# A change to a kernel

A Trainium2 kernel in Tile. Each change is traced through the code before it is run; then its result is given, and at the end why.

## The inputs

From the reference program:

~~~python
D_MODEL = 1024
BATCH = 1
SEQ = 4096
DEPTH = 1
HEAD_DIM = 64
SB_HEADS = 8
SW_HEADS = 8
SW_KV_HEADS = 2
SB_WIDTH = SB_HEADS * HEAD_DIM
SW_WIDTH = SW_HEADS * HEAD_DIM
SW_KV_WIDTH = SW_KV_HEADS * HEAD_DIM
MIX_WIDTH = SB_WIDTH + SW_WIDTH
WINDOW = 128
BLOCK = 128
RMS_EPS = 1e-6
NEG_INF = -1e30
IN_SPLIT_SIZES = (SB_WIDTH, SB_WIDTH, SB_WIDTH, SB_WIDTH, SW_WIDTH, SW_KV_WIDTH, SW_KV_WIDTH, SW_WIDTH)
IN_WIDTH = 4 * SB_WIDTH + 2 * SW_WIDTH + 2 * SW_KV_WIDTH
kernel_name = "hymba_stickbreak_swa_sink_adaln"
_drawn_inputs = setup_inputs
def setup_inputs(seed: int = 0) -> dict:
    key = jax.random.key(seed)
    ks = jax.random.split(key, 11)
    D = D_MODEL
    x = jax.random.normal(ks[0], (BATCH, SEQ, D), jnp.float32)
    c = jax.random.normal(ks[1], (BATCH, D), jnp.float32)
    w_ada = jax.random.normal(ks[2], (DEPTH, D, 3 * D), jnp.float32) * (0.5 * D ** -0.5)
    b_ada = jax.random.normal(ks[3], (DEPTH, 3 * D), jnp.float32) * 0.01
    norm_g = 1.0 + 0.01 * jax.random.normal(ks[4], (DEPTH, D), jnp.float32)
    w_in = jax.random.normal(ks[5], (DEPTH, D, IN_WIDTH), jnp.float32) * (D ** -0.5)
    sinks = jax.random.normal(ks[6], (DEPTH, SW_HEADS), jnp.float32) * 0.5
    w_out = jax.random.normal(ks[7], (DEPTH, MIX_WIDTH, D), jnp.float32) * (MIX_WIDTH ** -0.5)
    final_g = 1.0 + 0.01 * jax.random.normal(ks[8], (D,), jnp.float32)
    return {"x": x, "c": c, "w_ada": w_ada, "b_ada": b_ada, "norm_g": norm_g,
            "w_in": w_in, "sinks": sinks, "w_out": w_out, "final_g": final_g}
def setup_inputs(seed=0):
    import zlib
    import numpy as np
    out = dict(_drawn_inputs(seed))
    spreads = {}
    factors = {'b_ada': 8.0, 'norm_g': 8.0, 'sinks': 200.0, 'final_g': 200.0}
    for name, (base, spread) in spreads.items():
        noise = np.random.default_rng([zlib.crc32(name.encode()), seed]).standard_normal(out[name].shape)
        drawn = base * np.exp(spread * noise) if base else spread * noise
        out[name] = __import__('jax').numpy.asarray(drawn.astype(out[name].dtype))
    for name, factor in factors.items():
        out[name] = (out[name] * factor).astype(out[name].dtype)
    return out
~~~

## The kernel

This version passes the check below. Parts that the changes do not touch are left out, as marked.

~~~python
from contextlib import ExitStack
import concourse.bass as bass
import concourse.tile as tile
from concourse import mybir
from concourse._compat import with_exitstack
F32 = mybir.dt.float32
F16 = mybir.dt.float16
BF16 = mybir.dt.bfloat16
I32 = mybir.dt.int32
AF = mybir.ActivationFunctionType
ALU = mybir.AluOpType
PSUM = bass.MemoryType.PSUM
DRAM = bass.MemoryType.DRAM
D = 1024
KD = D // 128
NCH = 26
SBQ, SBK, SBV, SBG, SWQ, SWK, SWV, SWG = 0, 4, 8, 12, 16, 20, 21, 22
T = 512
NB = T // 128
EPS = 1e-6
HS = 16.0
WS = 1024.0
PROJ = 1.0 / (HS * WS)
# ... lines 24 to 29 stand in the diff
        self.tc, self.nc = tc, tc.nc
        self.x, self.c, self.w_ada, self.b_ada, self.norm_g = x[0], c, w_ada[0], b_ada, norm_g
        self.w_in, self.sinks, self.w_out, self.final_g, self.out = w_in[0], sinks, w_out[0], final_g, out[0]
# ... lines 33 to 35 left out
    def open_const(self, ctx):
# ... lines 37 to 39 left out
        d = ctx.enter_context(tc.tile_pool(name="dram", bufs=1, space=DRAM))
        self.wsc = [d.tile([128, KD, 2, 128], F16, name=f"wsc{i}") for i in range(NCH)]
# ... lines 42 to 48 stand in the diff
        self.s16 = p.tile([128, KD], F32, name="s16")
        self.sink = p.tile([128, 8], F32, name="sink")
        self.nsink = p.tile([128, 8], F32, name="nsink")
        self.mh = p.tile([128, 1], F32, name="mh")
        self.alive = p.tile([128, 4], F32, name="alive")
# ... lines 54 to 60 stand in the diff
    def mm(self):
        return self.P["mm"].tile([128, 512], F32, tag="mm", name="mm")
    def setup_small(self):
        nc = self.nc
        P = self.P
# ... lines 66 to 70 left out
        nc.gpsimd.affine_select(out=self.ident, in_=self.ident, pattern=[[-1, 128]],
                                compare_op=ALU.not_equal, fill=1.0, base=0, channel_multiplier=1)
        nc.vector.memset(self.mh, -0.5)
        nc.vector.memset(self.alive, 0.0)
        ps = self.mm()
        nc.tensor.transpose(ps[:, 0:40], rows[:, :], self.ident[0:40, 0:40])
        col = self.const.tile([128, 40], F32, name="col")
        nc.vector.tensor_copy(col, ps[:, 0:40])
        cond = self.const.tile([128, KD], F32, name="cond")
# ... lines 80 to 106 stand in the diff
        nc.vector.tensor_scalar(out=self.nsink, in0=self.sink, scalar1=-1.0, scalar2=None, op0=ALU.mult)
# ... lines 108 to 119 stand in the diff
                                fill=0.0, base=-128, channel_multiplier=-1)
# ... lines 121 to 143 stand in the diff
        nc.sync.dma_start(out=st, in_=self.w_in[:, c * 128:(c + 1) * 128].rearrange("(k p) n -> p k n", p=128))
        nc.scalar.activation(dst[:, :, 0, :], st, AF.Copy, scale=WS)
        nc.vector.scalar_tensor_tensor(out=dst[:, :, 1, :], in0=st, scalar=WS, in1=dst[:, :, 0, :],
                                       op0=ALU.mult, op1=ALU.subtract)
        nc.sync.dma_start(out=self.wsc[c][:], in_=dst)
    def w_prefetch(self, s, c):
        nc = self.nc
        t = self.P["w"].tile([128, KD, 2, 128], F16, tag="w", name="w")
        if self.wfirst and s == 0:
            self.split_chunk(c, t)
# ... lines 154 to 159 stand in the diff
        self.split_chunk(SWV, self.wv[:, :, :, 512:640])
    def rinv(self, ssq):
        nc = self.nc
        r = self.P["sm"].tile([128, 1], F32, tag="r", name="r")
# ... lines 164 to 189 stand in the diff
            for j in range(2):
                for i in range(2):
                    kk = k + j
                    nc.tensor.transpose(ps[:, j * 256 + i * 128: j * 256 + (i + 1) * 128],
                                        st[2 * g + i][:, kk * 128:(kk + 1) * 128], self.ident)
            h = self.P["h32"].tile([128, 2, 256], F32, tag="h32", name="h32")
            for j in range(2):
                kk = k + j
                nc.scalar.activation(h[:, j, :], ps[:, j * 256:(j + 1) * 256], AF.Identity,
                                     bias=self.s16[:, kk:kk + 1], scale=self.a16[:, kk:kk + 1])
# ... lines 200 to 210 stand in the diff
        items = []
        def part(k0):
            if k0 == 0:
                st["ps"] = self.mm()
                self.advance_w()
            w, hT, ps = self.wq[(s, c)], self.hT[s], st["ps"]
            for k in range(k0, k0 + 2):
                for i, (a, b) in enumerate(PASSES):
                    nc.tensor.matmul(out=ps, lhsT=w[:, k, a, :], rhs=hT[:, k, b, :],
                                     start=(k == 0 and i == 0), stop=(k == KD - 1 and i == 2))
            if k0 == KD - 2:
                evac(ps)
                del self.wq[(s, c)]
# ... lines 224 to 292 stand in the diff
        P = self.P
        sw = pair >= 4
        kkey = (s, 4) if sw else (s, pair)
        kt, q = self.k[kkey], self.q[(s, pair)]
        kp = self.kp[4 if sw else pair]
        z = P["z"].tile([128, 4, 256], F32, tag="z", name="z")
        for h in range(2):
# ... lines 300 to 319 stand in the diff
            nc.scalar.activation(nb, z, AF.Sigmoid, scale=-0.125)
            nc.scalar.activation(be, z, AF.Sigmoid, scale=0.125)
            nc.gpsimd.affine_select(out=be[:, :, 128:256], in_=be[:, :, 128:256], pattern=[[0, 4], [-1, 128]],
                                    compare_op=ALU.is_ge, fill=0.0, base=-1, channel_multiplier=1)
            d1 = self.d1.rearrange("p u n -> p (u n)")[:, ::-1]
            nbf = nb.rearrange("p u n -> p (u n)")[:, ::-1]
            nc.vector.tensor_tensor_scan(out=nbf, data0=nbf, data1=d1, initial=1.0, op0=ALU.mult, op1=ALU.max)
            if self.general:
                nc.vector.tensor_copy(self.carry[:, 2 * g:2 * g + 2, 2 * pair:2 * pair + 2].rearrange("p i h -> p h i"),
                                      nb[:, :, 0].rearrange("p (h i) -> p h i", i=2))
# ... lines 330 to 336 stand in the diff
            nm = P["sm"].tile([128, 4], F32, tag="nm", name="nm")
            sm = P["sm"].tile([128, 4], F32, tag="smm", name="smm")
            es = P["sm"].tile([128, 4], F32, tag="es", name="es")
            h0 = (pair - 4) * 2
            first = (s == 0 and g == 0 and not self.general)
            for u in range(4):
# ... lines 343 to 350 stand in the diff
                if c0:
                    nc.gpsimd.memset(p[:, u, 0:128], 0.0)
                nc.scalar.activation(p[:, u, c0:256], sp[:, u, c0:256], AF.Exp, scale=-1.0, bias=nm[:, u:u + 1],
                                     accum_out=sm[:, u:u + 1])
# ... lines 355 to 357 left out
            nc.scalar.activation(es, es, AF.Exp)
            nc.vector.tensor_tensor(out=sm, in0=sm, in1=es, op=ALU.add)
            nc.vector.reciprocal(sm, sm)
# ... lines 361 to 383 stand in the diff
            v = self.v[vb]
            for i, (a, e) in enumerate(PASSES):
# ... lines 386 to 390 left out
        cols = slice(g * 256, (g + 1) * 256)
# ... lines 392 to 395 left out
    def gate(self, s, pair, g, pv):
        nc = self.nc
        if g == 0:
            self.yT[(s, pair)] = self.P["yT"].tile([128, 2, T], F16, tag="yT", name="yT")
        y = self.yT[(s, pair)]
        cols = slice(g * 256, (g + 1) * 256)
        y32 = self.P["y32"].tile([128, 256], F32, tag="y32", name="y32")
        nc.vector.tensor_tensor(out=y32, in0=pv, in1=self.g[(s, pair)][:, cols], op=ALU.mult)
        nc.vector.tensor_copy(y[:, 0, cols], y32)
        nc.gpsimd.tensor_tensor(out=y[:, 1, cols], in0=y32, in1=y[:, 0, cols], op=ALU.subtract)
    def o_items(self, s, tb, row0):
        nc = self.nc
        st = {}
        items = []
        rows = bass.ds(row0 + tb * 128, 128)
        def part(n, m0):
            if n == 0 and m0 == 0:
                st["x"] = self.f32t()
                nc.sync.dma_start(out=st["x"], in_=self.x[rows, :])
            if m0 == 0:
                st["ps"] = self.mm()
            ps = st["ps"]
            for m in range(m0, m0 + 2):
                y = self.yT[(s, m)]
                for i, (a, b) in enumerate(PASSES):
                    nc.tensor.matmul(out=ps, lhsT=y[:, a, tb * 128:(tb + 1) * 128],
                                     rhs=self.wo[:, m, b, n * 512:(n + 1) * 512],
                                     start=(m == 0 and i == 0), stop=(m == 7 and i == 2))
            if m0 == 6:
                xt = st["x"]
                sl = slice(n * 512, (n + 1) * 512)
# ... lines 427 to 436 stand in the diff
            for m0 in range(0, 8, 2):
                items.append((1300.0, lambda n=n, m0=m0: part(n, m0)))
        return items
    def advance_w(self):
        if self.wpos < len(self.worder):
            s, c = self.worder[self.wpos]
            self.wpos += 1
            self.w_prefetch(s, c)
    def main(self):
# ... lines 446 to 471 stand in the diff
        self.groups = []
        def add(items, after=-1):
            for ns, f in items:
                fill.append((ns, f, after))
        def pair_groups(s, pair):
            for g in range(2):
                self.groups.append((len(fill), s, pair, g))
# ... lines 479 to 547 stand in the diff
            while done_s3[0] < after or (t < nt and due[t] <= start[i] and ready(t, i)):
                run_tick(t)
# ... lines 550 to 554 left out
    def reach_flag(self):
        nc = self.nc
        m = self.P["sm"].tile([128, 1], F32, tag="ssq", name="am")
        nc.vector.tensor_reduce(out=m, in_=self.alive, op=ALU.max, axis=mybir.AxisListType.X)
        ps = self.mm()
        nc.tensor.transpose(ps[0:1, 0:128], m, self.ident)
        nc.vector.tensor_reduce(out=m[0:1], in_=ps[0:1, 0:128], op=ALU.max, axis=mybir.AxisListType.X)
        self.flag = self.const.tile([1, 1], I32, name="flag")
        nc.vector.tensor_scalar(out=self.flag, in0=m[0:1], scalar1=0.0, scalar2=None, op0=ALU.is_gt)
# ... lines 564 to 579 stand in the diff
            d1 = P["d1"].tile([128, 4, 129], F32, tag="d1", name="d1o")
            zz = z[:, 4 * e:4 * e + 4, :]
            cr = self.carry[:, qb, 4 * e:4 * e + 4]
# ... lines 583 to 586 left out
            nc.scalar.activation(be, zz, AF.Sigmoid, scale=0.125)
            nbf = nb.rearrange("p u n -> p (u n)")[:, ::-1]
            d1f = d1.rearrange("p u n -> p (u n)")[:, ::-1]
# ... lines 590 to 600 stand in the diff
                for h in range(2):
# ... lines 602 to 605 left out
        nc.vector.tensor_tensor(out=acc, in0=pv, in1=acc, op=ALU.add)
    def run_general(self, ctx):
# ... lines 608 to 634 stand in the diff
        with tc.For_i(0, NS, 1) as s:
            self.hT, self.q, self.k, self.g, self.v, self.yT, self.wq = {}, {}, {}, {}, {}, {}, {}
            self.worder, self.wpos = [], 0
            row0 = s * T
            def chunk(c, evac):
                self.w_prefetch("G", c)
                run(self.chunk_items("G", c, evac))
            def attend(pair):
# ... lines 643 to 653 stand in the diff
            chunk(SWK, self.evac_k("G", 4, "ksw"))
# ... lines 655 to 658 left out
            for p in range(4):
                chunk(SBK + p, self.evac_k("G", p, "ksb"))
# ... lines 661 to 669 stand in the diff
            with tc.For_i(0, s * NB + 2, 1) as jj:
                for qb in range(NB):
                    idx = nc.s_assert_within(s * NB - jj + (qb + 1), 0, NS * NB + 2,
                                             skip_runtime_bounds_check_because="jj is at most s * NB + 1")
                    self.older(qb, idx)
            for p in range(4):
                for g in range(2):
                    self.gate("G", p, g, self.acc[:, p, g * 256:(g + 1) * 256])
            for tb in range(NB):
# ... lines 679 to 689 stand in the diff
        kn.open_work(wctx, "", BUFS)
# ... lines 691 to 700 stand in the diff
    import concourse.bacc as _bacc
# ... lines 702 to 704 left out
    for name in _INS:
        a = _np.ascontiguousarray(inputs[name])
        arrays[f"in_{name}_dram"] = a
        args.append(nc.dram_tensor(f"in_{name}_dram", a.shape, mybir.dt.from_np(a.dtype), kind="ExternalInput").ap())
    args.append(nc.dram_tensor("out_0_dram", tuple(inputs["x"].shape), F32, kind="ExternalOutput").ap())
# ... lines 710 to 713 left out
~~~

## The check

Each version is built for the chip and then run in the instruction-level simulator with its race detector on. The run must end, and the outputs must be finite and agree with the reference within bounds. A version can fail by a data race, a semaphore race, a deadlock, NaN or inf, wrong values, a read of memory that it has not written, or a refusal by the build. The simulator fills memory that was never written with NaN and refuses most reads of bytes that still belong to an earlier tile. Tile gives a tile its slot at its first write; tiles of one tag take their slots in the order in which the code first writes them, while other ready work may be reordered; a deadlock over slots is found when the kernel is built.

## Change 1, to the kernel above

~~~diff
--- before.py
+++ after.py
@@ -24,6 +24,7 @@
 YS = 1.0 / 16.0
 OUTS = 1.0 / (YS * WS)
 NEG = -1e30
+TICK = 5200.0
 PASSES = ((0, 0), (0, 1), (1, 0))
 class Kern:
     def __init__(self, tc, x, c, w_ada, b_ada, norm_g, w_in, sinks, w_out, final_g, out):
@@ -42,7 +43,7 @@
         self.ident = p.tile([128, 128], F32, name="ident")
         self.wo = p.tile([128, KD, 2, D], F16, name="wo")
         self.wv = p.tile([128, KD, 2, 640], F16, name="wv")
-        self.bias = p.tile([128, 8, 256], BF16, name="bias")
+        self.bias = p.tile([128, 256], BF16, name="bias")
         self.d1 = p.tile([128, 4, 256], BF16, name="d1")
         self.fg = p.tile([128, D], F32, name="fg")
         self.a16 = p.tile([128, KD], F32, name="a16")
@@ -54,7 +55,7 @@
     def open_work(self, ctx, sfx, bufs):
         self.P = {}
         for nm, n in bufs.items():
-            kw = dict(space=PSUM) if nm in ("mm", "z", "wt", "pv") else {}
+            kw = dict(space=PSUM) if nm in ("mm", "z", "pv") else {}
             self.P[nm] = ctx.enter_context(self.tc.tile_pool(name=nm + sfx, bufs=n, **kw))
     def f32t(self):
         return self.P["f"].tile([128, D], F32, tag="f", name="f")
@@ -80,27 +81,53 @@
         nc.scalar.activation(cond, col[:, 0:8], AF.Sigmoid)
         nc.vector.tensor_tensor(out=cond, in0=cond, in1=col[:, 0:8], op=ALU.mult)
         self.col, self.cond = col, cond
-    def setup_mod(self, which):
-        nc = self.nc
+    def mod_load(self, which, j, st):
+        c0 = which * D + j * 128
+        self.nc.sync.dma_start(out=st, in_=self.w_ada[:, c0:c0 + 128].rearrange("(k p) n -> p k n", p=128))
+    def mod_mm(self, ps, j, st):
+        for k in range(KD):
+            self.nc.tensor.matmul(out=ps[:, j:j + 1], lhsT=st[:, k, :], rhs=self.cond[:, k:k + 1],
+                                  start=(k == 0), stop=(k == KD - 1))
+    def mod_add(self, which, ps):
         mod = self.const.tile([128, KD], F32, name=f"mod{which}")
+        o = 16 + which * KD
+        self.nc.vector.tensor_tensor(out=mod, in0=ps[:, 0:KD], in1=self.col[:, o:o + KD], op=ALU.add)
+        return mod
+    def setup_x0(self):
+        nc = self.nc
+        stage = self.wo.rearrange("p m e n -> p m (e n)").bitcast(F32).rearrange("p m (k n) -> p m k n", n=128)
+        xs = [self.x_load(self.x[b * 128:(b + 1) * 128, :]) for b in range(2)]
+        for j in range(KD):
+            self.mod_load(1, j, stage[:, j])
+        xs += [self.x_load(self.x[b * 128:(b + 1) * 128, :]) for b in range(2, NB)]
+        xT = self.P["hT"].tile([128, KD, T], F32, tag="hT", name="xT")
+        for t in xs:
+            self.x_norm(t)
+        for k in range(KD):
+            ps = self.mm()
+            for b in range(NB):
+                nc.tensor.transpose(ps[:, b * 128:(b + 1) * 128], xs[b][:, k * 128:(k + 1) * 128], self.ident)
+            nc.vector.tensor_copy(xT[:, k, :], ps)
         ps = self.P["pv"].tile([128, 512], F32, tag="pv", name="modps")
         for j in range(KD):
-            st = self.f32t().rearrange("p (k n) -> p k n", n=128)
-            c0 = which * D + j * 128
-            nc.sync.dma_start(out=st, in_=self.w_ada[:, c0:c0 + 128].rearrange("(k p) n -> p k n", p=128))
-            for k in range(KD):
-                nc.tensor.matmul(out=ps[:, j:j + 1], lhsT=st[:, k, :], rhs=self.cond[:, k:k + 1],
-                                 start=(k == 0), stop=(k == KD - 1))
-        o = 16 + which * KD
-        nc.vector.tensor_tensor(out=mod, in0=ps[:, 0:KD], in1=self.col[:, o:o + KD], op=ALU.add)
-        return mod
-    def setup_ah(self):
-        nc = self.nc
-        scale = self.setup_mod(1)
+            self.mod_mm(ps, j, stage[:, j])
+        scale = self.mod_add(1, ps)
         nc.vector.tensor_scalar(out=self.a16, in0=scale, scalar1=1.0, scalar2=HS, op0=ALU.add, op1=ALU.mult)
         nc.vector.tensor_tensor(out=self.a16, in0=self.a16, in1=self.col[:, 8:16], op=ALU.mult)
-        shift = self.setup_mod(0)
+        for j in range(KD):
+            self.mod_load(0, j, stage[:, j])
+        ps = self.P["pv"].tile([128, 512], F32, tag="pv", name="modps")
+        for j in range(KD):
+            self.mod_mm(ps, j, stage[:, j])
+        shift = self.mod_add(0, ps)
         nc.vector.tensor_scalar(out=self.s16, in0=shift, scalar1=HS, scalar2=None, op0=ALU.mult)
+        self.advance_w()
+        hT = self.hT[0] = self.P["hT"].tile([128, KD, 2, T], F16, tag="hT", name="hT")
+        for k in range(KD):
+            nc.scalar.activation(xT[:, k, :], xT[:, k, :], AF.Identity, bias=self.s16[:, k:k + 1],
+                                 scale=self.a16[:, k:k + 1])
+            nc.vector.tensor_copy(hT[:, k, 0, :], xT[:, k, :])
+            nc.vector.tensor_tensor(out=hT[:, k, 1, :], in0=xT[:, k, :], in1=hT[:, k, 0, :], op=ALU.subtract)
     def setup_masks(self):
         nc = self.nc
         nc.sync.dma_start(out=self.sink, in_=self.sinks.to_broadcast([128, 8]))
@@ -108,12 +135,10 @@
         rel = self.P["y32"].tile([128, 256], F32, tag="y32", name="rel")
         nc.gpsimd.iota(rel, pattern=[[-1, 256]], base=128, channel_multiplier=1,
                        allow_small_or_imprecise_dtypes=True)
-        for h in range(8):
-            nc.vector.tensor_scalar(out=self.bias[:, h, :], in0=rel, scalar1=-8.0 * 2.0 ** -(h + 1), scalar2=None,
-                                    op0=ALU.mult)
-        nc.gpsimd.affine_select(out=self.bias, in_=self.bias, pattern=[[0, 8], [-1, 256]], compare_op=ALU.is_ge,
+        nc.vector.tensor_scalar(out=self.bias, in0=rel, scalar1=-1.0, scalar2=None, op0=ALU.mult)
+        nc.gpsimd.affine_select(out=self.bias, in_=self.bias, pattern=[[-1, 256]], compare_op=ALU.is_ge,
                                 fill=NEG, base=128, channel_multiplier=1)
-        nc.gpsimd.affine_select(out=self.bias, in_=self.bias, pattern=[[0, 8], [1, 256]], compare_op=ALU.is_ge,
+        nc.gpsimd.affine_select(out=self.bias, in_=self.bias, pattern=[[1, 256]], compare_op=ALU.is_ge,
                                 fill=NEG, base=-1, channel_multiplier=-1)
         nc.gpsimd.memset(self.d1, 1.0)
         nc.gpsimd.affine_select(out=self.d1, in_=self.d1, pattern=[[0, 4], [1, 256]], compare_op=ALU.is_ge,
@@ -121,23 +146,41 @@
     def setup_wo_items(self):
         nc = self.nc
         st = {}
-        def gate():
-            gate = self.setup_mod(2)
-            gb = self.f32t()
-            for k in range(KD):
-                gc = self.P["h32"].tile([128, 128], F32, tag="h32", name="gc")
-                nc.vector.tensor_copy(gc, gate[:, k:k + 1].to_broadcast([128, 128]))
-                ps = self.P["pv"].tile([128, 512], F32, tag="pv", name="gps")
-                nc.tensor.matmul(out=ps[:, 0:128], lhsT=gc, rhs=self.ident, start=True, stop=True)
-                nc.vector.tensor_copy(gb[:, k * 128:(k + 1) * 128], ps[:, 0:128])
-            st["gb"] = gb
-        def wo(m):
-            t = self.f32t()
-            nc.sync.dma_start(out=t, in_=self.w_out[m * 128:(m + 1) * 128, :])
+        def view(t):
+            return t.rearrange("p (k n) -> p k n", n=128)
+        def load(i):
+            if i >= 2 * KD:
+                return
+            t = st[i] = self.f32t()
+            if i < KD:
+                self.mod_load(2, i, view(t))
+            else:
+                nc.sync.dma_start(out=t, in_=self.w_out[(i - KD) * 128:(i - KD + 1) * 128, :])
+        def gates(i):
+            if i == 0:
+                st["ps"] = self.P["pv"].tile([128, 512], F32, tag="pv", name="modps")
+            self.mod_mm(st["ps"], i, view(st.pop(i)))
+            if i == KD - 1:
+                gate = self.mod_add(2, st["ps"])
+                gb = st["gb"] = self.f32t()
+                for k in range(KD):
+                    gc = self.P["y32"].tile([128, 128], F32, tag="y32", name="gc")
+                    nc.vector.tensor_copy(gc, gate[:, k:k + 1].to_broadcast([128, 128]))
+                    ps = self.P["pv"].tile([128, 512], F32, tag="pv", name="gps")
+                    nc.tensor.matmul(out=ps[:, 0:128], lhsT=gc, rhs=self.ident, start=True, stop=True)
+                    nc.vector.tensor_copy(gb[:, k * 128:(k + 1) * 128], ps[:, 0:128])
+        def wo(i):
+            t = st.pop(i)
+            m = i - KD
             nc.vector.scalar_tensor_tensor(out=t, in0=t, scalar=WS, in1=st["gb"], op0=ALU.mult, op1=ALU.mult)
             nc.scalar.activation(self.wo[:, m, 0, :], t, AF.Copy)
             nc.vector.tensor_tensor(out=self.wo[:, m, 1, :], in0=t, in1=self.wo[:, m, 0, :], op=ALU.subtract)
-        return [(0.0, gate)] + [(0.0, lambda m=m: wo(m)) for m in range(KD)]
+        def first():
+            load(0)
+        def step(i):
+            load(i + 1)
+            gates(i) if i < KD else wo(i)
+        return [(0.0, first)] + [(0.0, lambda i=i: step(i)) for i in range(2 * KD)]
     def split_chunk(self, c, dst):
         nc = self.nc
         st = self.f32t().rearrange("p (k n) -> p k n", n=128)
@@ -154,6 +197,8 @@
         else:
             nc.sync.dma_start(out=t, in_=self.wsc[c][:])
         self.wq[(s, c)] = t
+    def load_fg(self):
+        self.nc.sync.dma_start(out=self.fg, in_=self.final_g.unsqueeze(0).to_broadcast([128, D]))
     def split_wv(self):
         for i in range(4):
             self.split_chunk(SBV + i, self.wv[:, :, :, i * 128:(i + 1) * 128])
@@ -164,26 +209,29 @@
         nc.gpsimd.tensor_scalar(out=r, in0=ssq, scalar1=1.0 / D, scalar2=EPS, op0=ALU.mult, op1=ALU.add)
         nc.gpsimd.tensor_tensor(out=r, in0=r, in1=self.mh, op=ALU.pow)
         return r
-    def x_norm(self, src):
-        nc = self.nc
+    def x_load(self, src):
         xt = self.f32t()
-        nc.sync.dma_start(out=xt, in_=src)
+        self.nc.sync.dma_start(out=xt, in_=src)
+        return xt
+    def ssq(self, xt):
         junk = self.P["h32"].tile([128, D], BF16, tag="h32", name="junk")
         ssq = self.P["sm"].tile([128, 1], F32, tag="ssq", name="ssq")
-        nc.scalar.activation(junk, xt, AF.Square, accum_out=ssq)
-        r = self.rinv(ssq)
-        nc.vector.tensor_scalar(out=xt, in0=xt, scalar1=r, scalar2=None, op0=ALU.mult)
-        return xt
+        self.nc.scalar.activation(junk, xt, AF.Square, accum_out=ssq)
+        return self.rinv(ssq)
+    def x_norm(self, xt):
+        r = self.ssq(xt)
+        self.nc.vector.tensor_scalar(out=xt, in0=xt, scalar1=r, scalar2=None, op0=ALU.mult)
     def x_items(self, s, row0):
         nc = self.nc
-        items = []
         st = {}
         def load(g):
             if g == 0:
                 self.hT[s] = self.P["hT"].tile([128, KD, 2, T], F16, tag="hT", name="hT")
-            for i in range(2):
-                b = 2 * g + i
-                st[b] = self.x_norm(self.x[bass.ds(row0 + b * 128, 128), :])
+            for b in (2 * g, 2 * g + 1):
+                st[b] = self.x_load(self.x[bass.ds(row0 + b * 128, 128), :])
+        def norm(g):
+            for b in (2 * g, 2 * g + 1):
+                self.x_norm(st[b])
         def tr(g, k):
             hT = self.hT[s]
             ps = self.mm()
@@ -200,11 +248,11 @@
             cols = slice(g * 256, (g + 1) * 256)
             nc.vector.tensor_copy(hT[:, k:k + 2, 0, cols], h)
             nc.gpsimd.tensor_tensor(out=hT[:, k:k + 2, 1, cols], in0=h, in1=hT[:, k:k + 2, 0, cols], op=ALU.subtract)
+        out = []
         for g in range(2):
-            items.append((0.0, lambda g=g: load(g)))
-            for k in range(0, KD, 2):
-                items.append((440.0, lambda g=g, k=k: tr(g, k)))
-        return items
+            out.append(([(0.0, lambda g=g: load(g))], [(0.0, lambda g=g: norm(g))],
+                        [(440.0, lambda g=g, k=k: tr(g, k)) for k in range(0, KD, 2)]))
+        return out
     def chunk_items(self, s, c, evac):
         nc = self.nc
         st = {}
@@ -224,69 +272,77 @@
         for k0 in range(0, KD, 2):
             items.append((1300.0, lambda k0=k0: part(k0)))
         return items
-    def split_heads(self, ps, dst):
-        nc = self.nc
-        nc.scalar.activation(dst[0:64, 0], ps[0:64], AF.Copy, scale=PROJ)
-        nc.scalar.activation(dst[64:128, 1], ps[64:128], AF.Copy, scale=PROJ)
-        nc.vector.scalar_tensor_tensor(out=dst[64:128, 0], in0=ps[0:64], scalar=PROJ, in1=dst[0:64, 0],
+    def split_heads(self, ps, dst, scale=(PROJ, PROJ)):
+        nc = self.nc
+        a, b = scale
+        nc.scalar.activation(dst[0:64, 0], ps[0:64], AF.Copy, scale=a)
+        nc.scalar.activation(dst[64:128, 1], ps[64:128], AF.Copy, scale=b)
+        nc.vector.scalar_tensor_tensor(out=dst[64:128, 0], in0=ps[0:64], scalar=a, in1=dst[0:64, 0],
                                        op0=ALU.mult, op1=ALU.subtract)
-        nc.vector.scalar_tensor_tensor(out=dst[0:64, 1], in0=ps[64:128], scalar=PROJ, in1=dst[64:128, 1],
+        nc.vector.scalar_tensor_tensor(out=dst[0:64, 1], in0=ps[64:128], scalar=b, in1=dst[64:128, 1],
                                        op0=ALU.mult, op1=ALU.subtract)
     def evac_q(self, s, pair):
         def f(ps):
-            t = self.P["q"].tile([128, 2, T], F16, tag="q", name="q")
-            self.split_heads(ps, t)
+            nc = self.nc
+            t = self.P["q"].tile([128, 2, 2, T], F16, tag="q", name="q")
+            h = 2 * (pair - 4)
+            self.split_heads(ps, t[:, 0], (PROJ, PROJ) if pair < 4 else (PROJ * 2.0 ** (h - 2), PROJ * 2.0 ** (h - 1)))
+            nc.sync.dma_start(out=t[0:64, 1], in_=t[64:128, 0])
+            nc.sync.dma_start(out=t[64:128, 1], in_=t[0:64, 0])
             self.q[(s, pair)] = t
         return f
     def evac_k(self, s, pair, pool):
         def f(ps):
-            nc = self.nc
-            t = self.P[pool].tile([128, 2, 2, T], F16, tag=pool, name=pool)
-            self.split_heads(ps, t[:, 0])
-            nc.sync.dma_start(out=t[0:64, 1], in_=t[64:128, 0])
-            nc.sync.dma_start(out=t[64:128, 1], in_=t[0:64, 0])
+            t = self.P[pool].tile([128, 2, T], F16, tag=pool, name=pool)
+            self.split_heads(ps, t)
             self.k[(s, pair)] = t
         return f
     def evac_g(self, s, pair):
         def f(ps):
             nc = self.nc
             t = self.P["gs"].tile([128, T], F32, tag="gs", name="gs")
-            if pair < 4:
-                nc.scalar.activation(t, ps, AF.Sigmoid, scale=PROJ)
-            else:
-                nc.scalar.activation(t, ps, AF.Exp, scale=-PROJ)
-                nc.vector.tensor_scalar(out=t, in0=t, scalar1=1.0, scalar2=None, op0=ALU.add)
-                nc.vector.reciprocal(t, t)
+            nc.scalar.activation(t, ps, AF.Sigmoid, scale=PROJ)
             nc.vector.scalar_tensor_tensor(out=t, in0=ps, scalar=PROJ * YS / WS, in1=t, op0=ALU.mult, op1=ALU.mult)
             self.g[(s, pair)] = t
         return f
     def v_items(self, s, blk0):
         nc = self.nc
-        items = []
         st = {}
+        def evac(ps, tb, cols):
+            if tb not in st:
+                st[tb] = self.v[blk0 + tb] = self.P["v"].tile([128, 2, 640], F16, tag="v", name="v")
+            else:
+                self.vready.add(blk0 + tb)
+            t = st[tb]
+            nc.scalar.activation(t[:, 0, cols], ps, AF.Copy, scale=PROJ)
+            nc.vector.scalar_tensor_tensor(out=t[:, 1, cols], in0=ps, scalar=PROJ, in1=t[:, 0, cols],
+                                           op0=ALU.mult, op1=ALU.subtract)
         def part(tb, k0):
             if k0 == 0:
-                st["a"], st["b"] = self.mm(), self.mm()
-            hT, a_, b_ = self.hT[s], st["a"], st["b"]
-            cols = slice(tb * 128, (tb + 1) * 128)
+                st["ps"] = self.mm()
+            hT, ps = self.hT[s], st["ps"]
             for k in range(k0, k0 + 2):
                 for i, (b, a) in enumerate(PASSES):
-                    s0, s1 = (k == 0 and i == 0), (k == KD - 1 and i == 2)
-                    nc.tensor.matmul(out=a_, lhsT=hT[:, k, b, cols], rhs=self.wv[:, k, a, 0:512], start=s0, stop=s1)
-                    nc.tensor.matmul(out=b_[:, 0:128], lhsT=hT[:, k, b, cols], rhs=self.wv[:, k, a, 512:640],
-                                     start=s0, stop=s1)
+                    nc.tensor.matmul(out=ps, lhsT=hT[:, k, b, tb * 128:(tb + 1) * 128], rhs=self.wv[:, k, a, 0:512],
+                                     start=(k == 0 and i == 0), stop=(k == KD - 1 and i == 2))
             if k0 == KD - 2:
-                t = self.P["v"].tile([128, 2, 640], F16, tag="v", name="v")
-                nc.scalar.activation(t[:, 0, 0:512], a_, AF.Copy, scale=PROJ)
-                nc.scalar.activation(t[:, 0, 512:640], b_[:, 0:128], AF.Copy, scale=PROJ)
-                nc.vector.scalar_tensor_tensor(out=t[:, 1, 0:512], in0=a_, scalar=PROJ, in1=t[:, 0, 0:512],
-                                               op0=ALU.mult, op1=ALU.subtract)
-                nc.vector.scalar_tensor_tensor(out=t[:, 1, 512:640], in0=b_[:, 0:128], scalar=PROJ,
-                                               in1=t[:, 0, 512:640], op0=ALU.mult, op1=ALU.subtract)
-                self.v[blk0 + tb] = t
+                evac(ps, tb, slice(0, 512))
+        def shared(tb):
+            hT = self.hT[s]
+            if tb == 0:
+                st["sw"] = self.mm()
+            ps = st["sw"][:, tb * 128:(tb + 1) * 128]
+            for k in range(KD):
+                for i, (b, a) in enumerate(PASSES):
+                    nc.tensor.matmul(out=ps, lhsT=hT[:, k, b, tb * 128:(tb + 1) * 128], rhs=self.wv[:, k, a, 512:640],
+                                     start=(k == 0 and i == 0), stop=(k == KD - 1 and i == 2))
+            if tb == NB - 1:
+                for b in range(NB):
+                    evac(st["sw"][:, b * 128:(b + 1) * 128], b, slice(512, 640))
+        items = []
         for tb in range(NB):
-            for k0 in range(0, KD, 2):
-                items.append((1640.0, lambda tb=tb, k0=k0: part(tb, k0)))
+            items.append([(1300.0, lambda tb=tb, k0=k0: part(tb, k0)) for k0 in range(0, KD, 2)])
+        items.append([(1350.0, lambda tb=tb: shared(tb)) for tb in range(NB)])
         return items
     def att_s1(self, s, pair, g, st):
         nc = self.nc
@@ -300,20 +356,21 @@
             kh = (pair - 4) // 2 if sw else h
             for i in range(2):
                 qb = 2 * g + i
-                lhs = q[:, h, qb * 128:(qb + 1) * 128]
+                cols = slice(qb * 128, (qb + 1) * 128)
                 o = z[:, h * 2 + i, :]
                 if qb == 0:
                     for j in range(2):
-                        nc.tensor.matmul(out=o[:, 0:128], lhsT=lhs, rhs=kp[:, j, kh, :], start=(j == 0), stop=(j == 1))
+                        nc.tensor.matmul(out=o[:, 0:128], lhsT=q[:, j, h, cols], rhs=kp[:, kh, :],
+                                         start=(j == 0), stop=(j == 1))
                     for j in range(2):
-                        nc.tensor.matmul(out=o[:, 128:256], lhsT=lhs, rhs=kt[:, j, kh, 0:128],
+                        nc.tensor.matmul(out=o[:, 128:256], lhsT=q[:, j, h, cols], rhs=kt[:, kh, 0:128],
                                          start=(j == 0), stop=(j == 1))
                 else:
                     for j in range(2):
-                        nc.tensor.matmul(out=o, lhsT=lhs, rhs=kt[:, j, kh, (qb - 1) * 128:(qb + 1) * 128],
+                        nc.tensor.matmul(out=o, lhsT=q[:, j, h, cols], rhs=kt[:, kh, (qb - 1) * 128:(qb + 1) * 128],
                                          start=(j == 0), stop=(j == 1))
         if g == 0 and (not sw or pair == 7):
-            nc.sync.dma_start(out=kp, in_=kt[:, :, :, T - 128:T])
+            nc.sync.dma_start(out=kp, in_=kt[:, :, T - 128:T])
         if not sw:
             nb = P["nb"].tile([128, 4, 256], F32, tag="nb", name="nb")
             be = P["beta"].tile([128, 4, 256], F32, tag="beta", name="beta")
@@ -330,7 +387,7 @@
             elif s * NB + 2 * g >= 2:
                 nc.vector.tensor_tensor(out=self.alive, in0=self.alive, in1=nb[:, :, 0], op=ALU.max)
             nc.vector.tensor_tensor(out=be[:, :, 0:255], in0=be[:, :, 0:255], in1=nb[:, :, 1:256], op=ALU.mult)
-            st["w"] = be
+            w = be
         else:
             sp = P["nb"].tile([128, 4, 256], F32, tag="nb", name="sp")
             p = P["beta"].tile([128, 4, 256], F32, tag="beta", name="p")
@@ -343,8 +400,8 @@
                 h = h0 + u // 2
                 c0 = 128 if (first and u % 2 == 0) else 0
                 bias = self.bias0 if (self.general and g == 0 and u % 2 == 0) else self.bias
-                nc.vector.tensor_tensor_reduce(out=sp[:, u, c0:256], in0=z[:, u, c0:256], in1=bias[:, h, c0:256],
-                                               scale=-0.125, scalar=self.nsink[:, h:h + 1], op0=ALU.add, op1=ALU.min,
+                nc.vector.tensor_tensor_reduce(out=sp[:, u, c0:256], in0=z[:, u, c0:256], in1=bias[:, c0:256],
+                                               scale=-2.0 ** -(h + 1), scalar=self.nsink[:, h:h + 1], op0=ALU.add, op1=ALU.min,
                                                accum_out=nm[:, u:u + 1])
             for u in range(4):
                 c0 = 128 if (first and u % 2 == 0) else 0
@@ -361,23 +418,21 @@
             for u in range(4):
                 nc.gpsimd.tensor_scalar(out=p[:, u, :], in0=p[:, u, :], scalar1=sm[:, u:u + 1], scalar2=1.0,
                                         op0=ALU.mult, op1=ALU.mult)
-            st["w"] = p
-    def att_s2(self, s, pair, g, st):
-        nc = self.nc
-        w = st["w"]
-        wt = self.P["wt"].tile([128, 2, 512], F32, tag="wt", name="wt")
-        for h in range(2):
-            for c in range(4):
-                nc.tensor.transpose(wt[:, h, c * 128:(c + 1) * 128],
-                                    w[:, h * 2 + c // 2, (c % 2) * 128:(c % 2 + 1) * 128], self.ident)
-        wT = self.P["wT"].tile([128, 2, 2, 512], F16, tag="wT", name="wT")
-        nc.scalar.activation(wT[:, 0], wt, AF.Copy, scale=WS)
-        nc.vector.scalar_tensor_tensor(out=wT[:, 1], in0=wt, scalar=WS, in1=wT[:, 0], op0=ALU.mult, op1=ALU.subtract)
-        st["wT"] = wT
+            w = p
+        self.split_w(w.rearrange("p u n -> p (u n)"), st)
+    def split_w(self, w, st):
+        nc = self.nc
+        t = st["w"] = self.P["w16"].tile([128, 2, D], F16, tag="w16", name="w16")
+        nc.scalar.activation(t[:, 0], w, AF.Copy, scale=WS)
+        nc.vector.scalar_tensor_tensor(out=t[:, 1], in0=w, scalar=WS, in1=t[:, 0], op0=ALU.mult, op1=ALU.subtract)
+    def att_s2(self, st):
+        wT = st["wT"] = self.P["wT"].tile([128, 2, KD, 128], F16, tag="wT", name="wT")
+        for e in range(2):
+            self.nc.sync.dma_start_transpose(out=wT[:, e], in_=st["w"][:, e, :])
     def att_s3(self, s, pair, g, st, blk0):
         nc = self.nc
         sw = pair >= 4
-        wT = st["wT"]
+        wT = st["wT"].rearrange("p e (h c) n -> p e h (c n)", h=2)
         pv = self.P["pv"].tile([128, 256], F32, tag="pv", name="pv")
         b = blk0 + 2 * g
         for n, (vb, c0, c1, o0) in enumerate(((b, 128, 384, 0), (b - 1, 0, 128, 0), (b + 1, 384, 512, 128))):
@@ -427,10 +482,7 @@
                 nc.vector.scalar_tensor_tensor(out=xt[:, sl], in0=ps, scalar=OUTS, in1=xt[:, sl],
                                                op0=ALU.mult, op1=ALU.add)
                 if n == 1:
-                    junk = self.P["h32"].tile([128, D], BF16, tag="h32", name="junk")
-                    ssq = self.P["sm"].tile([128, 1], F32, tag="ssq", name="ssq")
-                    nc.scalar.activation(junk, xt, AF.Square, accum_out=ssq)
-                    r = self.rinv(ssq)
+                    r = self.ssq(xt)
                     nc.vector.scalar_tensor_tensor(out=xt, in0=xt, scalar=r, in1=self.fg, op0=ALU.mult, op1=ALU.mult)
                     nc.sync.dma_start(out=self.out[rows, :], in_=xt)
         for n in range(2):
@@ -446,26 +498,21 @@
         nc = self.nc
         NS = self.NS
         self.hT, self.q, self.k, self.g, self.v, self.yT, self.wq = {}, {}, {}, {}, {}, {}, {}
-        self.kp = [self.P["kp"].tile([128, 2, 2, 128], F16, name=f"kp{i}") for i in range(5)]
-        swq = [(SWK, 4)]
-        order = [SWK, SWQ, SWG] + [SWQ + 1, SWG + 1, SWQ + 2, SWG + 2, SWQ + 3, SWG + 3]
+        self.kp = [self.P["kp"].tile([128, 2, 128], F16, name=f"kp{i}") for i in range(5)]
+        order = [SWK] + [SWG + p for p in range(4)] + [SWQ + p for p in range(4)]
         for p in range(4):
             order += [SBK + p, SBQ + p, SBG + p]
         self.worder = [(s, c) for s in range(NS) for c in order]
         self.wpos = 0
+        self.vready = {-1}
         self.setup_small()
-        self.setup_ah()
-        xi = self.x_items(0, 0)
-        for _, f in xi:
-            f()
         self.setup_masks()
         for i in range(5):
             nc.gpsimd.memset(self.kp[i], 0.0)
         v0 = self.P["v"].tile([128, 2, 640], F16, tag="v", name="v")
         nc.gpsimd.memset(v0, 0.0)
         self.v[-1] = v0
-        nc.sync.dma_start(out=self.fg, in_=self.final_g.unsqueeze(0).to_broadcast([128, D]))
-        self.advance_w()
+        self.setup_x0()
         self.advance_w()
         fill = []
         ticks = []
@@ -479,69 +526,79 @@
         last_group = {}
         for s in range(NS):
             add(self.chunk_items(s, SWK, self.evac_k(s, 4, "ksw")))
+            for p in range(4):
+                add(self.chunk_items(s, SWG + p, self.evac_g(s, 4 + p)))
+                if s == 0 and p == 1:
+                    add([(0.0, self.split_wv)])
             if s == 0:
-                add([(0.0, self.split_wv)])
-            for p in range(4):
+                add([(0.0, self.load_fg)])
+            vi = self.v_items(s, s * NB)
+            add(self.chunk_items(s, SWQ, self.evac_q(s, 4)))
+            pair_groups(s, 4)
+            nv = 5 if s else 3
+            vo = [0, 1, 4, 2, 3]
+            for i in vo[:nv]:
+                add(vi[i])
+            for p in range(1, 4):
                 add(self.chunk_items(s, SWQ + p, self.evac_q(s, 4 + p)))
-                add(self.chunk_items(s, SWG + p, self.evac_g(s, 4 + p)))
                 pair_groups(s, 4 + p)
-                if p == 0:
-                    add(self.v_items(s, s * NB))
-                if s > 0 and p >= 1:
+                if s > 0:
                     add(self.o_items(s - 1, p - 1, (s - 1) * T), last_group[s - 1])
+                elif p < 3:
+                    add(vi[vo[2 + p]])
             if s > 0:
                 add(self.o_items(s - 1, 3, (s - 1) * T), last_group[s - 1])
-            else:
-                add(self.setup_wo_items())
+            wo = self.setup_wo_items() if s == 0 else []
             xi = self.x_items(s + 1, (s + 1) * T) if s + 1 < NS else []
             for p in range(4):
-                add(self.chunk_items(s, SBK + p, self.evac_k(s, p, "ksb")))
-                add(self.chunk_items(s, SBQ + p, self.evac_q(s, p)))
-                add(self.chunk_items(s, SBG + p, self.evac_g(s, p)))
+                chunks = [self.chunk_items(s, SBK + p, self.evac_k(s, p, "ksb")),
+                          self.chunk_items(s, SBQ + p, self.evac_q(s, p)),
+                          self.chunk_items(s, SBG + p, self.evac_g(s, p))]
+                for j, ch in enumerate(chunks):
+                    for it in ch:
+                        add([it])
+                        if wo:
+                            add([wo.pop(0)])
+                    if xi and p in (1, 2) and j < 2:
+                        add(xi[p - 1][j])
                 pair_groups(s, p)
-                if xi:
-                    if p == 1:
-                        add(xi[:len(xi) // 2])
-                    if p == 2:
-                        add(xi[len(xi) // 2:])
+                if xi and p in (1, 2):
+                    add(xi[p - 1][2])
             last_group[s] = len(self.groups) - 1
         for tb in range(NB):
             add(self.o_items(NS - 1, tb, (NS - 1) * T), last_group[NS - 1])
         G = self.groups
         state = [dict() for _ in G]
-        nt = 2 * (len(G) + 1)
-        pos = [0]
+        nt = 2 * len(G) + 2
         done_s3 = [-1]
         def run_tick(t):
             g = t // 2
             if t % 2 == 0:
-                if g >= 1:
-                    _, s, p, gg = G[g - 1]
-                    self.att_s2(s, p, gg, state[g - 1])
                 if g < len(G):
                     _, s, p, gg = G[g]
                     self.att_s1(s, p, gg, state[g])
-            elif g >= 1:
+                return
+            if g >= 1:
                 _, s, p, gg = G[g - 1]
                 self.att_s3(s, p, gg, state[g - 1], s * NB)
                 state[g - 1] = None
                 done_s3[0] = g - 1
+            if g < len(G):
+                self.att_s2(state[g])
         def ready(t, i):
             g = t // 2
             if t % 2 == 0:
-                if g < len(G):
-                    return G[g][0] <= i
-                return True
+                return g >= len(G) or G[g][0] <= i
             if g >= 1:
                 _, s, p, gg = G[g - 1]
-                return (s * NB + 2 * gg + 1) in self.v
+                return (s * NB + 2 * gg + 1) in self.vready
             return True
         start = [0.0]
         for ns, _, _ in fill:
             start.append(start[-1] + ns)
         pr = [start[G[2 * n][0]] for n in range(len(G) // 2)]
         pr.append(pr[-1] + 16000.0)
-        due = [pr[j // 4] + (j % 4) / 4.0 * (pr[j // 4 + 1] - pr[j // 4]) for j in range(2 * len(G))]
+        due = [pr[j // 4] + (j % 4) * min(TICK, (pr[j // 4 + 1] - pr[j // 4]) / 4.0) for j in range(2 * len(G))]
         due += [pr[-1]] * (nt - len(due))
         t = 0
         for i, (ns, f, after) in enumerate(fill):
@@ -564,16 +621,16 @@
     def older(self, qb, idx):
         nc = self.nc
         P = self.P
-        kt = P["kv"].tile([128, 2, 8, 128], F16, tag="ko", name="ko")
+        kt = P["kv"].tile([128, 8, 128], F16, tag="ko", name="ko")
         vt = P["kv"].tile([128, 2, 512], F16, tag="vo", name="vo")
-        nc.sync.dma_start(out=kt, in_=self.kd[bass.ds(idx, 1)].rearrange("o p j h n -> (o p) j h n"))
+        nc.sync.dma_start(out=kt, in_=self.kd[bass.ds(idx, 1)].rearrange("o p h n -> (o p) h n"))
         nc.sync.dma_start(out=vt, in_=self.vd[bass.ds(idx, 1)].rearrange("o p j n -> (o p) j n"))
         z = P["z"].tile([128, 8, 128], F32, tag="z", name="zo")
         for h in range(8):
             for j in range(2):
-                nc.tensor.matmul(out=z[:, h, :], lhsT=self.q[("G", h // 2)][:, h % 2, qb * 128:(qb + 1) * 128],
-                                 rhs=kt[:, j, h, :], start=(j == 0), stop=(j == 1))
-        wt = P["wt"].tile([128, 8, 128], F32, tag="wt", name="wto")
+                nc.tensor.matmul(out=z[:, h, :], lhsT=self.q[("G", h // 2)][:, j, h % 2, qb * 128:(qb + 1) * 128],
+                                 rhs=kt[:, h, :], start=(j == 0), stop=(j == 1))
+        st = {"w": P["w16"].tile([128, 2, D], F16, tag="w16", name="w16o")}
         for e in range(2):
             nb = P["nb"].tile([128, 4, 129], F32, tag="nb", name="nbo")
             be = P["beta"].tile([128, 4, 128], F32, tag="beta", name="beo")
@@ -590,11 +647,11 @@
             nc.vector.tensor_tensor_scan(out=nbf, data0=nbf, data1=d1f, initial=1.0, op0=ALU.mult, op1=ALU.max)
             nc.vector.tensor_copy(cr, nb[:, :, 0])
             nc.vector.tensor_tensor(out=be, in0=be, in1=nb[:, :, 1:129], op=ALU.mult)
-            for h in range(4):
-                nc.tensor.transpose(wt[:, 4 * e + h, :], be[:, h, :], self.ident)
-        wT = P["wT"].tile([128, 2, 8, 128], F16, tag="wT", name="wTo")
-        nc.scalar.activation(wT[:, 0], wt, AF.Copy, scale=WS)
-        nc.vector.scalar_tensor_tensor(out=wT[:, 1], in0=wt, scalar=WS, in1=wT[:, 0], op0=ALU.mult, op1=ALU.subtract)
+            w, t = be.rearrange("p u n -> p (u n)"), st["w"][:, :, 512 * e:512 * e + 512]
+            nc.scalar.activation(t[:, 0], w, AF.Copy, scale=WS)
+            nc.vector.scalar_tensor_tensor(out=t[:, 1], in0=w, scalar=WS, in1=t[:, 0], op0=ALU.mult, op1=ALU.subtract)
+        self.att_s2(st)
+        wT = st["wT"]
         pv = P["pv"].tile([128, 4, 128], F32, tag="pv", name="pvo")
         for p in range(4):
             for i, (a, b) in enumerate(PASSES):
@@ -608,27 +665,27 @@
         tc, nc = self.tc, self.nc
         NS = self.NS
         self.general, self.wfirst = True, False
-        self.open_work(ctx, "g", dict(f=3, hT=1, w=2, q=4, ksb=1, ksw=1, kp=1, v=4, nb=1, beta=2, wT=1, gs=5, h32=1,
-                                      y32=1, yT=8, sm=4, d1=1, kv=1, gp=1, mm=2, z=1, wt=1, pv=2))
+        self.open_work(ctx, "g", dict(f=3, hT=1, w=2, q=4, ksb=1, ksw=1, kp=1, v=4, nb=1, beta=1, w16=1, wT=1, gs=5,
+                                      h32=1, y32=1, yT=8, sm=4, d1=1, kv=1, gp=1, mm=4, z=1, pv=2))
         dp = ctx.enter_context(tc.tile_pool(name="dramg", bufs=1, space=DRAM))
         nblk = NS * NB + 3
-        self.kd = dp.tile([nblk, 128, 2, 8, 128], F16, name="kd")
+        self.kd = dp.tile([nblk, 128, 8, 128], F16, name="kd")
         self.vd = dp.tile([nblk, 128, 2, 512], F16, name="vd")
         gp = self.P["gp"]
         self.acc = gp.tile([128, 4, T], F32, name="acc")
         self.carry = gp.tile([128, NB, 8], F32, name="carry")
-        self.bias0 = gp.tile([128, 8, 256], BF16, name="bias0")
+        self.bias0 = gp.tile([128, 256], BF16, name="bias0")
         vprev = gp.tile([128, 2, 640], F16, name="vprev")
-        self.kp = [self.P["kp"].tile([128, 2, 2, 128], F16, name=f"kpg{i}") for i in range(5)]
+        self.kp = [self.P["kp"].tile([128, 2, 128], F16, name=f"kpg{i}") for i in range(5)]
         for t in self.kp + [vprev]:
             nc.vector.memset(t, 0.0)
         nc.vector.tensor_copy(self.bias0, self.bias)
-        nc.vector.memset(self.bias0[:, :, 0:128], NEG)
-        zero = self.P["f"].tile([128, 2, 8, 128], F16, tag="f", name="zero")
+        nc.vector.memset(self.bias0[:, 0:128], NEG)
+        zero = self.P["f"].tile([128, 1024], F16, tag="f", name="zero")
         nc.vector.memset(zero, 0.0)
         for i in range(3):
-            nc.sync.dma_start(out=self.kd[i], in_=zero)
-            nc.sync.dma_start(out=self.vd[i], in_=zero[:, :, 0:4, :].rearrange("p j h n -> p j (h n)"))
+            nc.sync.dma_start(out=self.kd[i], in_=zero.rearrange("p (h n) -> p h n", n=128))
+            nc.sync.dma_start(out=self.vd[i], in_=zero.rearrange("p (j n) -> p j n", n=512))
         def run(items):
             for _, f in items:
                 f()
@@ -643,11 +700,14 @@
                 for g in range(2):
                     st = {}
                     self.att_s1("G", pair, g, st)
-                    self.att_s2("G", pair, g, st)
+                    self.att_s2(st)
                     self.att_s3("G", pair, g, st, 0)
-            run(self.x_items("G", row0))
+            for g in self.x_items("G", row0):
+                for it in g:
+                    run(it)
             self.v[-1] = vprev
-            run(self.v_items("G", 0))
+            for it in self.v_items("G", 0):
+                run(it)
             for tb in range(NB):
                 nc.sync.dma_start(out=self.vd[bass.ds(s * NB + (tb + 3), 1)].rearrange("o p j n -> (o p) j n"),
                                   in_=self.v[tb][:, :, 0:512])
@@ -661,9 +721,9 @@
                 kt = self.k[("G", p)]
                 for tb in range(NB):
                     nc.sync.dma_start(
-                        out=self.kd[bass.ds(s * NB + (tb + 3), 1), :, :, 2 * p:2 * p + 2, :].rearrange(
-                            "o p j h n -> (o p) j h n"),
-                        in_=kt[:, :, :, tb * 128:(tb + 1) * 128])
+                        out=self.kd[bass.ds(s * NB + (tb + 3), 1), :, 2 * p:2 * p + 2, :].rearrange(
+                            "o p h n -> (o p) h n"),
+                        in_=kt[:, :, tb * 128:(tb + 1) * 128])
                 chunk(SBQ + p, self.evac_q("G", p))
                 chunk(SBG + p, self.evac_g("G", p))
                 attend(p)
@@ -679,11 +739,15 @@
                 run(self.o_items("G", tb, row0))
             nc.vector.tensor_copy(vprev, self.v[NB - 1])
             nc.vector.tensor_copy(self.bias0, self.bias)
-BUFS = dict(f=4, hT=2, w=3, q=2, ksb=2, ksw=1, kp=1, v=5, nb=1, beta=2, wT=1, gs=3, h32=1, y32=2, yT=12, sm=4,
-            mm=2, z=1, wt=1, pv=2)
+BUFS = dict(f=4, hT=2, w=3, q=2, ksb=2, ksw=1, kp=1, v=5, nb=1, beta=2, w16=1, wT=1, gs=5, h32=2, y32=1, yT=12, sm=2,
+            mm=4, z=1, pv=2)
+def finish(tc, kn):
+    reach = tc.nc.values_load(kn.flag[0:1, 0:1], min_val=0, max_val=1)
+    with tc.If(reach > 0):
+        with ExitStack() as gctx:
+            kn.run_general(gctx)
 @with_exitstack
 def body(ctx, tc, x, c, w_ada, b_ada, norm_g, w_in, sinks, w_out, final_g, out):
-    nc = tc.nc
     kn = Kern(tc, x, c, w_ada, b_ada, norm_g, w_in, sinks, w_out, final_g, out)
     kn.open_const(ctx)
     with ExitStack() as wctx:
@@ -691,10 +755,7 @@
         with tc.manual_schedule():
             kn.main()
             kn.reach_flag()
-    reach = nc.values_load(kn.flag[0:1, 0:1], min_val=0, max_val=1)
-    with tc.If(reach > 0):
-        with ExitStack() as gctx:
-            kn.run_general(gctx)
+    finish(tc, kn)
 _INS = ["x", "c", "w_ada", "b_ada", "norm_g", "w_in", "sinks", "w_out", "final_g"]
 def kernel(**inputs):
     import numpy as _np
~~~

### Trace

1. Hunks, in the diff's order.
 - `TICK`; `bias` shrinks to [128,256]; the PSUM pool `wt` goes.
 - `setup_x0` replaces `setup_ah`: `wo` as an F32 stage, four `f` tiles, `xT` in tag `hT`, two `pv` tiles.
 - Masks: one bias for all heads.
 - `setup_wo_items`: 17 small items using `f`, `pv`, `y32`.
 - `load_fg`, `x_load`, `ssq`, `x_norm`; `x_items` returns load, norm and transpose lists.
 - `split_heads` takes scales; q gains the swapped copy, k loses it; sigmoid for all gates.
 - `v_items`: one `mm` bank shared by four blocks, and `vready`.
 - Attention: `w16`, `dma_start_transpose`, no `wt`.
 - `main`: new fill order and ticks. The general path follows. `BUFS` changes.

2. Bias algebra. The old score is `(z + bias_h) * -0.125` with bias `-8 * 2^-(h+1) * rel`, which gives `rel * 2^-(h+1) - z/8`. The new one is `(z' - rel) * -2^-(h+1)`, with q scaled by `2.0 ** (h - 2)` for the first head and one power more for the second. That gives z * 2^(h-2) * 2^-(h+1) = z/8. Unmasked `rel` values are integers no larger than 256, exact in BF16. The largest q factor is 2^5, within F16 for these inputs. This closes.

3. q/k halves. `t[:, 0, 0]` holds hi over lo, `t[:, 0, 1]` holds lo over hi, and `t[:, 1]` is swapped by two DMAs. Summing j over `q[:, j, h]` against a single `kt[:, kh]` gives all four products for either head parity. Closed.

4. Transposes. Flat column block h*4+c of w16 becomes `wT[:, e, h*4+c, :]`, and `"p e (h c) n -> p e h (c n)"` restores the old order. The data is F16, the partition count is 128, and the destination is SBUF, as the Trainium skill's DMA page asks. Only SP issues transposes, so that page's two-stream corruption does not arise. Whether the builder accepts the 3-D output is not printed.

5. PSUM. Main: mm 4 banks + z 2 + pv 2 = 8. General: 4 + 2 + 2 = 8. In `shared(tb)` each 128-column group is finished before the next `start`. The PSUM page says `first_mm` clears bits, not data, so earlier columns survive. `modps` columns behave the same way. `modps` holds one `pv` slot across items; `att_s3` and `gps` can use the other, since slots come from a free pool. Closed.

6. SBUF in bytes. Const: 32768 + 20480 + 512 + 2048 + 4096 + 512 = 60416. Work: f 16384, hT 32768, w 12288, q 8192, ksb 4096, ksw 2048, kp 2560, v 12800, nb 4096, beta 8192, w16 4096, wT 4096, gs 10240, h32 4096, y32 1024, yT 24576 = 151552. The sum is 211968 against about 212,800, and the small tiles add about 800. It fits narrowly; where `rows` lives is left out, so this stays a small doubt.

7. `setup_x0`. `stage` covers 8 x 4 KiB, exactly `wo`. `wo` is rewritten only after `mod_mm` has read it. The four xs take all four `f` slots, and `advance_w` needs one only after the transposes that free them. `xT` and `hT[0]` fill the two hT slots. Closed.

8. v, q and gs slots. In s = 1 the first v evacuation (pr+3900) precedes the last `att_s3` of s = 0 (pr+5200). It needs only the slot of v[-1], whose last read was one s3 earlier. In s = 0 tick 5 waits for `vready` 3, added after SWQ+2. At SWQ+3 the loop runs ticks 5 and 6 before its evacuation, freeing the old q. gs holds four SW tiles plus pair 3: five. Weight order SWK, SWG x4, SWQ x4, then SB triples matches the fill. Closed.

9. `f` slots in s = 0, with `f=4`. `wo` has 17 entries: first, then step 0 to step 15. Pair 0 has 3 x 4 chunk items, so it pops first and steps 0 to 10. Pair 1's SBK chunk pops steps 11, 12, 13, 14. Step 14 runs `load(i + 1)`, which is tile 15, then `wo(14)`. Live afterwards: `gb` and tile 15.

10. Next comes `add(xi[p - 1][j])` with p = 1, j = 0. This is `load(0)`, two `x_load` tiles. Live: gb, tile 15, x0, x1, which is four of four. The next item is SBQ+1 `part(0)`, which calls `self.advance_w()`. Does that take an `f` tile? Twelve SW/SB chunks plus SBK+1 came earlier: indices 0 to 12. With two initial prefetches, wpos is 15, the entry (0, SBK+2). Since `s == 0`, `if self.wfirst and s == 0` calls `split_chunk`, which calls `self.f32t()`. `wfirst` is set in left-out lines, but s = 0 is the pass that must fill `wsc`, so it is taken as true. That is a fifth tile.

11. Who frees a slot? gb and tile 15 are last read in step 15, popped after this `part(0)`. x0 and x1 are read by `norm(0)`, added after the SBQ chunk. No holder is released by anything written earlier. `split_chunk` puts an ACT `activation` and a DVE `scalar_tensor_tensor` behind its load. Step 15 then puts its own DVE and ACT operations after those.

12. Is it a cycle? If engines keep the written order, which `with tc.manual_schedule():` suggests, DVE waits at the split for the load, the load waits for a slot, and the slot waits for step 15 behind it on DVE. If ready work may overtake, step 15 needs no new slot and would run first, breaking the cycle. The body of `manual_schedule` is not printed. Hand-placed ticks and `ready` checks fit a fixed order.

13. Other peaks of `f`. Pair 1's SBK chunk peaks at gb, one loaded tile and the split, then one more load: four. At pair 2 the wo tiles are gone. For s > 0 no split runs. Only the place in step 10 exceeds four.

14. General path. f = 3 suffices because `wfirst` is False; v = 4 plus `vprev`; q = 4 serves `older`; `kd` shapes agree with [128, 8, 128]. Closed.

15. Weighing. The numerics and most slots close. The one finding is the five live `f` tiles in four slots, a slot deadlock at build under written order. Space and the transpose form are lesser doubts. The forecast is a deadlock, with real room for a pass if the scheduler lets step 15 overtake.

Verdict before the run: it deadlocks (chance of passing: 39 in 100).

### Result

The version deadlocked.

~~~text
DeadlockException: Deadlock detected!
Tile f_1884 (needed by I-1885, InstDMACopy from kernel.py::187) is waiting for a slot of tag 'f' (without tag= or offset=, a tile's tag is its name) of pool 'f' (bufs=4); all of that tag's slots are held by f_1694, f_1872, f_1878, f_1880.
If the tiles on a line above must be live at the same time, raise bufs= for their tag or give some of them another tag.
  line 771, in kernel: with tile.TileContext(nc) as tc:
~~~

## Trying a fix

Steps 10 to 12 found it: f_1884, with I-1885 at line 187, is the split's stage. By creation order, f_1694 is likely gb, f_1872 tile 15, f_1878 and f_1880 the x tiles. Step 15 must be issued before x loads; a fifth buffer would exceed step 6's space.

~~~diff
--- before.py
+++ after.py
@@ -561,4 +561,6 @@
                             add([wo.pop(0)])
                     if xi and p in (1, 2) and j < 2:
+                        while wo:
+                            add([wo.pop(0)])
                         add(xi[p - 1][j])
                 pair_groups(s, p)
~~~

After SBK+1 exactly one of the 17 wo items remains. It now reads gb and tile 15 for the last time before load(0), so two x tiles and one split need three of four slots. The moved item costs 0.0 and the fill length stays equal, so group indices and tick times stand. SBUF and PSUM totals do not change. A hidden fault in the transposes, narrow SBUF or the general path remains the risk. Chance of passing: 77 in 100.

The patched version passed the check.

The run confirms that issuing the last `wo` item ahead of the x loads clears the deadlock; the patched version was not run on a chip. The patch cures the fault for the check and gives up only the place of step 15 behind SBQ+1's first `part`. "Step 15 must be issued before x loads" is too strong: coming after `load(0)` but before SBQ+1's `part(0)`, it would also release `gb` and tile 15 in time.

## Why change 1 failed

The rule that decides: tiles of one tag that are live at the same time need that many `bufs`, and where the written order is kept, a request must not stand before the last use that frees its slot if that use stands, on its engine, behind work that waits for the request. That the order was kept here is inferred from the deadlock and from the patch, since the body of `manual_schedule` is not printed.

Before the change, `add(self.setup_wo_items())` put the whole gate and w_out setup into the fill ahead of pair 0's chunks. `gb` and the w_out tiles were therefore finished before any x load of the next superblock, and no `advance_w` fell between the items.

On a chip. The build stops while the instructions are being ordered, so no program exists and nothing reaches a chip.

The trace in hindsight. Steps 9 to 12 decided it, and the message lists exactly four holders. Step 10 rested on `wfirst`, whose setting is left out, and step 12 on the unprinted `manual_schedule`; there the cycle was left open between written order and overtaking. The result settles that step 15 did not rescue the split. The doubts about space in step 6 and about the 3-D transpose output in step 4 are settled for the check by the patched version, which keeps both. No second fault showed.

To carry over. When setup work is broken into items interleaved with a pipeline, count at each item every live tile of a shared tag, including a tile held across items and the one a nested prefetch takes, against its `bufs`. Where the schedule keeps the written order, check that the release of a holder is written before the request that needs the slot.
